# A change to a kernel

A Trainium2 kernel in raw Bass. Each change is traced through the code before it is run; then its result is given, and at the end why.

## The inputs

From the reference program:

~~~python
D_MODEL = 1024
BATCH = 1
SEQ = 1024
DEPTH = 1
N_MIXERS = 3
CHUNK = 64
Q_BLOCK = 128
RMS_EPS = 1e-6
LN_EPS = 1e-5
CONV_WIDTH = D_MODEL
CONV_K = 31
FOX_HEAD_DIM = 64
FOX_HEADS = D_MODEL // FOX_HEAD_DIM
FOX_WIDTH = FOX_HEADS * FOX_HEAD_DIM
SSM_WIDTH = D_MODEL
SSM_GROUP = 16
SSM_GROUPS = SSM_WIDTH // SSM_GROUP
SSM_STATE = 64
DT_MIN = 1e-3
DT_MAX = 1e-1
N_CONV_LAYERS = len(range(0, DEPTH, N_MIXERS))
N_FOX_LAYERS = len(range(1, DEPTH, N_MIXERS))
N_SSM_LAYERS = len(range(2, DEPTH, N_MIXERS))
kernel_name = "interleaved_conv_fox_s5_trunk"
~~~

The reference program's inputs, by name, type and shape:

~~~text
x: float32 [1, 1024, 1024]
norm_g: float32 [1, 1024]
a_w_in: float32 [1, 1024, 3072]
a_conv_w: float32 [1, 31, 1024]
a_conv_b: float32 [1, 1024]
a_ln_g: float32 [1, 1024]
a_ln_b: float32 [1, 1024]
a_w_out: float32 [1, 1024, 1024]
b_w_in: float32 [0, 1024, 4112]
b_f_bias: float32 [0, 16]
b_q_norm: float32 [0, 64]
b_k_norm: float32 [0, 64]
b_w_out: float32 [0, 1024, 1024]
c_w_in: float32 [0, 1024, 2048]
c_log_dt: float32 [0, 64]
c_a_re: float32 [0, 64, 64]
c_a_im: float32 [0, 64, 64]
c_b_re: float32 [0, 64, 64, 16]
c_b_im: float32 [0, 64, 64, 16]
c_c_re: float32 [0, 64, 16, 64]
c_c_im: float32 [0, 64, 16, 64]
c_d: float32 [0, 1024]
c_w_glu: float32 [0, 1024, 1024]
c_b_glu: float32 [0, 1024]
c_w_out: float32 [0, 1024, 1024]
~~~

## The kernel

This version passes the check below. Parts that the changes do not touch are left out, as marked.

~~~python
from contextlib import ExitStack
import concourse.bass as bass
from concourse import mybir
F32 = mybir.dt.float32
F32R = mybir.dt.float32r
ALU = mybir.AluOpType
ACT = mybir.ActivationFunctionType
P = 128
HALF = 512
RMS_EPS = 1e-6
# ... lines 11 to 86 stand in the diff
        def sb(name, shape, dt=F32, into=ctx):
            return into.enter_context(nc.sbuf_tensor(name, shape, dt))
        def sem(name):
            return ctx.enter_context(nc.semaphore(name))
        nat = sb("nat", [P, NT, D])
        x_hi = sb("x_hi", [P, KC, T], F32R)
# ... lines 93 to 99 stand in the diff
        rms = sb("rms", [P, NT])
        half_neg = sb("half_neg", [P, NT])
        stats = sb("stats", [P, NT, KC // 2, 6])
        mean_var = sb("mean_var", [P, NT, 2])
# ... lines 104 to 125 stand in the diff
        consts_in = sem("consts_in")
        xt_in = [[sem(f"xt_in{h}{k}") for k in range(KC)] for h in range(NH)]
        x_in = [sem(f"x_in{t}") for t in range(NT)]
        raw_in = [sem(f"raw_in{i}") for i in range(2)]
        x_sq_in = [sem(f"x_sq_in{t}") for t in range(NT)]
# ... lines 131 to 134 left out
        hn_ready = sem("hn_ready")
        xlo_pool = sem("xlo_pool")
        exponent_ready = sem("exponent_ready")
        pads_ready = sem("pads_ready")
# ... lines 139 to 149 left out
        wlo_ready = sem("wlo_ready")
        unit_ready = {k: sem(f"{k}_ready") for k in "abg"}
# ... lines 152 to 157 stand in the diff
        ct_ready = sem("ct_ready")
        ct_copied = sem("ct_copied")
# ... lines 160 to 170 left out
        vlo_ready = sem("vlo_ready")
        y_ready = sem("y_ready")
        y_added = sem("y_added")
        y_out = sem("y_out")
        PASSES = [(0, 1), (1, 1), (0, 0), (1, 0), (2, 0), (3, 0), (2, 1), (3, 1)]
        PASSES += [(m, h) for m in range(4, NU) for h in range(NH)]
        JOBS = []
# ... lines 178 to 187 stand in the diff
        BANK, USES = {}, [0] * 4
        USE = {}
        for n, job in enumerate(JOBS):
            BANK[job] = n % 4 if n < ROUND4 else NORM_BANKS[(n - ROUND4) % 2]
            USE[job] = USES[BANK[job]]
            USES[BANK[job]] += 1
        CONV_JOBS = [(j, h) for kind, j, h in JOBS if kind == "conv"]
# ... lines 195 to 204 stand in the diff
        def last_bank(piece):
            which, b = LAST_BANKS[piece]
            return (acc if which == A else mm)[:, b, 0:HALF // 2]
        def bank(job):
            return mm[:, BANK[job], :]
        def free(job):
            return bank_free[BANK[job]]
        def wait_bank(pe, job):
            if USE[job]:
                pe.wait_ge(bank_free[BANK[job]], USE[job])
        def arrival(j, h):
# ... lines 216 to 227 stand in the diff
            return slice(n * HALF + piece * HALF // 2, n * HALF + (piece + 1) * HALF // 2)
        def half(h):
            return slice(h * HALF, (h + 1) * HALF)
# ... lines 231 to 234 left out
        def wait_lo(engine, h, k):
            before = [(hh, kk) for hh in range(NH) for kk in range(KC) if (hh, kk) <= (h, k)]
# ... lines 237 to 240 left out
        def _(sp):
# ... lines 242 to 290 left out
        def _(pe):
# ... lines 292 to 298 left out
                    ins = nc.tensor.matmul(bank(("unit", m, h)), w[:, m % 3, k, :], xx[:, k, half(h)],
                                           start=(k == 0 and i == 0), stop=(k == KC - 1 and i == 2))
# ... lines 301 to 325 left out
            def project(m, h):
                pe.wait_ge(wlo_ready, m)
                wait_bank(pe, ("unit", m, h))
                for k in range(KC):
# ... lines 330 to 350 stand in the diff
                pe.wait_ge(norm_dve, TPH // 2 * (h + 1))
                pe.wait_ge(norm_act, TPH // 2 * (h + 1))
                for i in range(TPH):
                    t = TPH * h + i
                    ins = nc.tensor.transpose(bank(("norm", k, h))[:, i * P:(i + 1) * P],
                                              nat[:, t, k * P:(k + 1) * P], ident[:])
                ins.then_inc(nt_ready, 1)
            def out_product(dst, t, n, k, cols=slice(0, HALF)):
                for i, (v, w) in enumerate(terms(x_hi, x_lo, *wo[n, k // 2])):
                    ins = nc.tensor.matmul(dst, v[:, k, t * P:(t + 1) * P], w[:, k % 2, cols],
                                           start=(k == 0 and i == 0), stop=(k == KC - 1 and i == 2))
                return ins
# ... lines 363 to 366 left out
            project_pair()
            for m, h in PASSES[4:]:
# ... lines 369 to 412 stand in the diff
                ins.then_inc(y_ready, 1)
        @block.scalar
        def _(act):
            act.dma_start(chan[:], per_channel).then_inc(consts_in, 16)
            act.dma_start(ident[:], identity).then_inc(consts_in, 16)
# ... lines 418 to 421 left out
            def split_raw(k):
                act.wait_ge(xt_in[1][k], 16)
                nc.scalar.activation(x_hi[:, k, half(1)], nat[:, k, half(1)], ACT.Copy,
                                     scale=norm_g[:, k:k + 1]).then_inc(xhi_raw, 1)
            def split_first(part):
                act.wait_ge(raw_in[0] if part else w0_in, 16)
                ks = slice(part * KC // 2, (part + 1) * KC // 2)
                cols = slice(part * KC * P // 2, (part + 1) * KC * P // 2)
# ... lines 430 to 445 left out
            def count_used(m):
                kind, _ = UNITS[m]
                act.wait_ge(unit_ready[kind], NH * nth(kind, m))
            def read_unit(m, h):
                kind, j = UNITS[m]
                act.wait_ge(unit_ready[kind], arrival(j, h) if kind == "b" else NH * (nth(kind, m) - 1) + h + 1)
                if kind == "b":
                    if j >= 1:
                        act.wait_ge(u_ready, arrival(j - 1, h))
                    nc.scalar.activation(sig[:, h, :], bank(("unit", m, h)), ACT.Sigmoid).then_inc(sig_ready, 1)
                    act.wait_ge(sig_ready, arrival(j, h) - 1)
                    act.sem_inc(free(("unit", m, h)), 1)
# ... lines 458 to 472 stand in the diff
                                     bank(("conv", j, h)).rearrange("p (t c) -> p t c", c=P),
                                     ACT.Copy).then_inc(ct_copied, 1)
                act.wait_ge(ct_copied, CT[j, h])
                act.sem_inc(free(("conv", j, h)), 1)
            def split_wo(r):
                m = NU + r
                n, kp = divmod(r, KC // 2)
                act.wait_ge(raw_in[m % 2], 16 * (m // 2 + 1))
                nc.scalar.activation(wo[n, kp][0][:],
                                     raw[:, m % 2, :].rearrange("p (k n) -> p k n", k=2),
                                     ACT.Copy).then_inc(whi_ready, 1)
            def normalise(h):
                act.wait_ge(shift_ready, h + 1)
                for t in range(TPH * h + TPH // 2, TPH * (h + 1)):
                    nc.scalar.activation(nat[:, t, :], nat[:, t, :], ACT.Identity, scale=rstd[:, t:t + 1],
                                         bias=shift[:, t:t + 1]).then_inc(norm_act, 1)
            def act_norm(k, h):
# ... lines 490 to 496 left out
                act.sem_inc(free(("norm", k, h)), 1)
            def split_v(k, h):
                act.wait_ge(v_ready, KC * h + k + 1)
                part = slice(HALF * h, HALF * (h + 1))
                nc.scalar.activation(x_hi[:, k, part], sgate[:, k, part], ACT.Copy).then_inc(vhi_ready, 1)
# ... lines 502 to 517 left out
            sigmoid_scaled()
            split_w(3)
# ... lines 520 to 586 stand in the diff
                                        ALU.mult).then_inc(diag_ready, 1)
            def make_hn(h, k):
# ... lines 589 to 591 left out
                nc.vector.scalar_tensor_tensor(nat[:, k, half(h)], nat[:, k, half(h)], norm_g[:, k:k + 1],
                                               acc[:, h, :], ALU.mult, ALU.mult).then_inc(hn_ready, 1)
# ... lines 594 to 611 left out
                nc.vector.tensor_copy(sig[:, 1, :], bank(("unit", 0, 1))).then_inc(free(("unit", 0, 1)), 1)
# ... lines 613 to 620 left out
            def conv_in(m, h):
                _, j = UNITS[m]
                dve.wait_ge(unit_ready["a"], arrival(j, h))
                if (j, h) == (0, 1):
                    dve.wait_ge(sig_scaled, 3)
# ... lines 626 to 679 stand in the diff
                dve.wait_ge(ct_copied, need)
                for t in tiles:
                    nc.vector.bn_stats(stats[:, t, g, :], nat[:, t, 2 * g * P:2 * (g + 1) * P]).then_inc(stats_ready, 1)
            def moments(h):
                tiles = range(TPH * h, TPH * (h + 1))
# ... lines 685 to 689 left out
            def normalise(h):
# ... lines 691 to 697 left out
            def gate(k, h):
# ... lines 699 to 705 left out
            def split_v(k, h):
                part = slice(h * HALF, (h + 1) * HALF)
                dve.wait_ge(vhi_ready, KC * h + k + 1)
                nc.vector.tensor_tensor(x_lo[:, k, part], sgate[:, k, part], x_hi[:, k, part].bitcast(F32),
                                        ALU.subtract).then_inc(vlo_ready, 1)
            def add_x(q):
                t, n = OUTPUTS[q]
                dve.wait_ge(x_in[t], 16)
                dve.wait_ge(y_ready, q + 1)
                part = (slice(None), t, slice(n * HALF, (n + 1) * HALF))
                nc.vector.tensor_tensor(nat[part], out_bank(q), nat[part], ALU.add).then_inc(y_added, 1)
            split_first(0)
            dve.wait_ge(consts_in, 32)
            split_raw(0)
            split_first(1)
# ... lines 721 to 726 stand in the diff
            for k in range(KC):
                if k + 1 < KC:
# ... lines 729 to 734 left out
            for k in range(KC):
# ... lines 736 to 739 left out
                    split_x(1, k - 1)
                if k == 5:
# ... lines 742 to 801 stand in the diff
            dve.wait_ge(x_in[t], 16)
# ... lines 803 to 810 stand in the diff
                part = slice(TPH * h, TPH * (h + 1))
                pool.wait_ge(mv_ready, TPH * (h + 1))
                nc.gpsimd.tensor_scalar(var_eps[:, part], mean_var[:, part, 1], 1.0, LN_EPS, ALU.mult,
                                        ALU.add).then_inc(veps_ready, 1)
# ... lines 815 to 829 left out
            def finish_w_lo(m):
                pool.wait_ge(whi_ready, m + 1)
                nc.gpsimd.tensor_tensor(w_lo[:, m % 3, :, :].rearrange("p k n -> p (k n)"), raw[:, m % 2, :],
                                        w_hi[:, m % 3, :, :].rearrange("p k n -> p (k n)").bitcast(F32),
                                        ALU.subtract).then_inc(wlo_ready, 1)
            def finish_wo_lo(r):
                m = NU + r
                pool.wait_ge(whi_ready, m + 1)
# ... lines 838 to 843 stand in the diff
                inverse_rms(t)
            finish_w_lo(2)
            finish_w_lo(3)
# ... lines 847 to 884 stand in the diff
    import concourse.bacc as bacc
    from concourse.bass_utils import run_bass_kernel_spmd
    def arr(name):
        return np.asarray(inputs[name])
# ... lines 889 to 894 stand in the diff
    w_in = w_in.reshape(KC, P, 3, KC, P).transpose(2, 3, 1, 0, 4).reshape(3, KC, P, KC * P)
# ... lines 896 to 910 stand in the diff
~~~

## The check

Each version is built for the chip and then run in the instruction-level simulator with its race detector on. The run must end, and the outputs must be finite and agree with the reference within bounds. A version can fail by a data race, a semaphore race, a deadlock, NaN or inf, wrong values, a read of memory that it has not written, or a refusal by the build. The simulator fills memory that was never written with NaN and refuses most reads of bytes that still belong to an earlier tile.

## Change 1, to the kernel above

~~~diff
--- before.py
+++ after.py
@@ -11,76 +11,69 @@
 LN_EPS = 1e-5
 STAGES = [("ab", 0), ("ab", 1), ("ab", 2), ("ab", 3), ("ab", 4), ("g", 0), ("ab", 5), ("g", 1),
           ("ab", 6), ("g", 2), ("ab", 7), ("g", 3), ("g", 4), ("g", 5), ("g", 6), ("g", 7)]
-TAPS0, TAPS1, TAPS6 = 9, 6, 16
-GPSIMD_PARTS = [(0, (0, 1), range(0, TAPS0)), (1, (0, 1), range(0, TAPS1)),
-                (3, (0, 1), range(0, 31)), (6, (0,), range(0, 31)), (6, (1,), range(0, TAPS6))]
-VECTOR_PARTS = [(0, (0, 1), range(TAPS0, 31)), (1, (0, 1), range(TAPS1, 31)),
-                (2, (0, 1), range(0, 31)), (4, (0, 1), range(0, 31)), (5, (0, 1), range(0, 31)),
-                (7, (0,), range(0, 31)), (7, (1,), range(0, 31)), (6, (1,), range(TAPS6, 31))]
-JOINS = {0: 3, 1: 12}
-TRANSPOSE_LATE = [[], [], [], [(7, 1)], [], [], [], [], [(6, 1)]]
-CONV_TRANSPOSES = {(6, 1): [(0, 0)],
-                   (7, 1): [(0, 1)],
-                   (11, 0): [(1, 0), (1, 1)],
-                   (13, 1): [(2, 0)],
-                   (14, 0): [(2, 1)],
-                   (16, 0): [(4, 0)],
-                   (17, 0): [(4, 1)],
-                   (18, 1): [(3, 0)],
-                   (19, 1): [(3, 1), (5, 0)],
-                   (20, 1): [(5, 1)],
-                   (21, 1): [(6, 0)],
-                   (22, 1): [(7, 0)]}
-STATS_AT = {15: [0], 19: [1], 23: [2]}
-STEPS_BY = [(0, 0, 0), (0, 0, 0), (2, 8, 8), (8, 9, 14), (17, 22, 25), (25, 25, 29), (33, 36, 36), (38, 45, 46),
-            (48, 48, 58), (64, 64, 67), (67, 71, 71), (74, 74, 75), (81, 85, 90), (90, 90, 93), (93, 97, 113),
-            (113, 114, 116), (116, 116, 123), (132, 132, 137), (140, 146, 147), (147, 147, 163),
-            (163, 163, 176), (176, 176, 194), (196, 196, 208), (213, 214, 224)]
-PRODUCTS_BY = [(0, 0), (0, 0), (0, 1), (4, 4), (5, 6), (10, 10), (10, 14), (15, 16), (16, 18), (20, 24),
-               (27, 27), (27, 31), (35, 35), (37, 37), (38, 40), (41, 46), (47, 49), (50, 53), (58, 61),
-               (64, 70), (74, 80), (80, 83), (87, 89), (99, 100)]
-W_LO_AT = [0, 0, 0, 0, 0, 3, 5, 7, 16, 16, 16, 22, 26, 30, 31, 38, 40, 44, 48, 51, 63, 68, 75, 82]
-WO_LO_AT = [(0, 4), (1, 3), (2, 2), (3, 3)]
+POOL_TILES = (1, 4)
+VECTOR_TILES = (0, 2, 3, 5, 6, 7)
+ROUNDS = [(chain, k) for k in range(1, 16) for chain in ("before", "odd", "sum") if (chain, k) != ("before", 15)]
+CONV_TRANSPOSES = {(6, 1): [(0, 0), (0, 1)],
+                   (10, 0): [(2, 0), (2, 1)],
+                   (10, 1): [(1, 0), (1, 1)],
+                   (13, 0): [(3, 0), (3, 1)],
+                   (17, 0): [(5, 0), (5, 1)],
+                   (18, 0): [(4, 0), (4, 1)],
+                   (20, 0): [(6, 0), (6, 1)],
+                   (21, 1): [(7, 0), (7, 1)]}
+STATS_AT = {12: [0], 14: [1], 20: [2]}
+NORM_AT = {(22, 0): (0, 1), (22, 1): (2, 3), (23, 0): (4, 5, 6, 7)}
+STEPS_BY = {2: (0, 0, 7), 3: (7, 14, 30), 4: (30, 30, 47), 5: (47, 48, 48),
+            6: (48, 48, 65), 7: (65, 73, 80), 8: (80, 80, 97), 9: (97, 105, 112),
+            10: (112, 112, 131), 11: (131, 131, 144), 12: (144, 144, 144), 13: (144, 144, 161),
+            14: (161, 161, 179), 15: (179, 186, 192), 16: (192, 192, 208), 17: (208, 208, 227),
+            18: (227, 234, 240), 19: (240, 240, 256), 20: (256, 256, 275), 21: (275, 275, 288),
+            22: (288, 288, 288), 23: (288, 288, 288)}
+FIRSTS_BY = {2: (3, 3), 3: (3, 3), 4: (3, 3), 5: (3, 3),
+             6: (6, 6), 7: (6, 6), 8: (6, 9), 9: (9, 9),
+             10: (9, 9), 11: (9, 9), 12: (9, 9), 13: (12, 12),
+             14: (12, 12), 15: (12, 12), 16: (15, 15), 17: (15, 15),
+             18: (15, 15), 19: (18, 18), 20: (18, 18), 21: (18, 18),
+             22: (18, 18), 23: (18, 18)}
+PRODUCTS_BY = {2: (0, 0), 3: (0, 0), 4: (6, 10), 5: (13, 17),
+               6: (20, 25), 7: (28, 32), 8: (35, 39), 9: (42, 46),
+               10: (47, 47), 11: (54, 58), 12: (61, 65), 13: (68, 73),
+               14: (76, 80), 15: (83, 87), 16: (90, 94), 17: (94, 94),
+               18: (94, 94), 19: (94, 94), 20: (94, 94), 21: (94, 94),
+               22: (94, 94), 23: (94, 94)}
+W_LO_AT = {4: 0, 5: 0, 6: 0, 7: 8, 8: 15, 9: 23, 10: 30, 11: 37, 12: 44, 13: 49,
+           14: 57, 15: 64, 16: 72, 17: 79, 18: 86, 19: 93, 20: 96, 21: 96, 22: 96, 23: 96}
 LAG = 1
 LO_BY_POOL = ((), (0, 1, 5))
 W1_AT = 5
 DIAG_AT = {2: [4], 3: [5, 6], 4: [7]}
 ROWS_AT, SQUARE_AT = (2, 3, 4, 5), (-1, 1, 2, 3)
 SPREAD_AT = (6, 5)
-STEPS_MOMENTS = 0
-STEPS_NORM = (2, 6)
-RSTD_AT = 4
-NORM_AT = 3
-STREAM_STEPS = (0, 0, 3, 3, 3, 2, 3, 3, 2)
-STREAM_PRODUCTS = (0, 0, 2, 1, 0, 1, 0, 0, 0)
-WO_HI_AT = {1: 1, 2: 2, 4: 3, 6: 4, 7: 5}
 def gated_conv_layer(nc, x, x_t, w_in, w_out, per_channel, identity, out):
     T, D = x.shape
     NT, KC = T // P, D // P
-    TAPS = per_channel.shape[1] // KC - 4
-    PAD = TAPS - 1
+    HT = (per_channel.shape[1] // KC - 4) // 2
+    PAD = HT - 1
     NH = T // HALF
     TPH = HALF // P
     UNITS = [m for kind, j in STAGES for m in ([("b", j), ("a", j)] if kind == "ab" else [("g", j)])]
     NU = len(UNITS)
     PART = {"a": 0, "b": 1, "g": 2}
-    AHEAD = 2
-    STEPS = [(j, halves, k) for j, halves, taps in VECTOR_PARTS for k in [*taps, "join"]]
-    STEPS[-1:] = [(6, (1,), "even"), (6, (1,), "odd")]
-    for j, at in JOINS.items():
-        STEPS.insert([n for n, (i, _, _) in enumerate(STEPS) if i == j + 1][at], (j, (0, 1), "gpsimd"))
-    FIRST_TAP = {(j, h): taps[0] for j, halves, taps in VECTOR_PARTS for h in halves}
-    STEP_END = {(j, h): n + 1 for n, (j, halves, _) in enumerate(STEPS) for h in halves}
-    VECTOR_TILES = [j for j, halves, _ in VECTOR_PARTS if 0 in halves]
-    GPSIMD_TILES = sorted({j for j, _, _ in GPSIMD_PARTS})
-    PRODUCTS = [(j, halves, k) for j, halves, taps in GPSIMD_PARTS for k in taps]
-    PRODUCT_END = {(j, h): n + 1 for n, (j, halves, _) in enumerate(PRODUCTS) for h in halves}
-    SUM_OF, SUM_END = [], {}
-    for i, (j, halves, taps) in enumerate(GPSIMD_PARTS):
-        base = len(SUM_OF) - i
-        SUM_OF += [base + max(k, 1) for k in taps]
-        SUM_END.update({(j, h): SUM_OF[-1] for h in halves})
-    LATE = [jh for tiles in TRANSPOSE_LATE for jh in tiles]
+    Q = HALF // 2
+    STEPS = [(j, *step) for j in VECTOR_TILES for step in [("both", 0), *ROUNDS, ("less", 0), ("y_odd", 0), ("y_even", 0)]]
+    STEP = {step: n + 1 for n, step in enumerate(STEPS)}
+    STEP_END = {j: STEP[j, "y_even", 0] for j in VECTOR_TILES}
+    FIRSTS = [(j, chain) for j in VECTOR_TILES for chain in ("odd", "before", "sum")]
+    FIRST = {first: n + 1 for n, first in enumerate(FIRSTS)}
+    SUMS = [(j, *step) for j in POOL_TILES for step in [("both", 0), *ROUNDS, ("less", 0), ("y_odd", 0), ("y_even", 0)]]
+    SUM = {step: n + 1 for n, step in enumerate(SUMS)}
+    SUM_END = {j: SUM[j, "y_even", 0] for j in POOL_TILES}
+    PRODUCTS = [(j, chain, k) for j in POOL_TILES
+                for chain, k in [("odd", 0), ("before", 0), ("sum", 0), *ROUNDS]]
+    PRODUCT = {product: n + 1 for n, product in enumerate(PRODUCTS)}
+    PRODUCT_END = {j: PRODUCT[j, "sum", HT - 1] for j in POOL_TILES}
+    SLOTTED = [product for product in PRODUCTS if product[2] > 0]
     NWO = NH * KC // 2
     ctx = ExitStack()
     with ctx:
@@ -93,7 +86,7 @@
         x_lo = sb("x_lo", [P, KC, T], F32R)
         sgate = sb("sgate", [P, KC, T])
         raw = sb("raw", [P, 2, KC * P])
-        chan = sb("chan", [P, KC * (TAPS + 4)])
+        chan = sb("chan", [P, KC * (2 * HT + 4)])
         ident = sb("ident", [P, P])
         ones = sb("ones", [P, P])
         mean_sq = sb("mean_sq", [P, NT])
@@ -104,22 +97,25 @@
         var_eps = sb("var_eps", [P, NT])
         rstd = sb("rstd", [P, NT])
         shift = sb("shift", [P, NT])
-        conv_w = chan[:, 0:KC * TAPS].rearrange("p (j k) -> p j k", k=TAPS)
+        w_sum = sb("w_sum", [P, KC, HT])
+        bias_twice = sb("bias_twice", [P, KC])
+        w_even = chan[:, 0:KC * HT].rearrange("p (j k) -> p j k", k=HT)
+        w_odd = chan[:, KC * HT:2 * KC * HT].rearrange("p (j k) -> p j k", k=HT)
         conv_b, ln_g, ln_b, norm_g = (
-            chan[:, KC * (TAPS + i):KC * (TAPS + i + 1)] for i in range(4))
+            chan[:, KC * (2 * HT + i):KC * (2 * HT + i + 1)] for i in range(4))
         sig = sb("sig", [P, 2, HALF])
         first = ExitStack()
         with first:
             w_hi = sb("w_hi", [P, 3, KC, P], F32R, first)
             w_lo = sb("w_lo", [P, 3, KC, P], F32R, first)
-            u = sb("u", [P, 4, PAD + T], F32, first)
-            dconv = sb("dconv", [P, T], F32, first)
-            pconv = sb("pconv", [P, 2, T], F32, first)
-            prod = sb("prod", [P, 3, T], F32, first)
+            u = sb("u", [P, 4, 3, PAD + HALF], F32, first)
+            before = sb("before", [P, 1 + HALF], F32, first)
+            dconv = sb("dconv", [P, 2, HALF], F32, first)
+            pool_before = sb("pool_before", [P, 1 + HALF], F32, first)
+            pconv = sb("pconv", [P, 2, HALF], F32, first)
+            prod = sb("prod", [P, 4, HALF], F32, first)
         wo = {}
-        for n, kp in [(0, 0), (0, 1), (0, 2), (0, 3), (1, 2), (1, 3), (1, 0), (1, 1)]:
-            if (n, kp) == (1, 0):
-                sb("space", [P, 4 * PAD])
+        for n, kp in [(1, 1), (1, 2), (1, 3), (0, 0), (0, 1), (0, 2), (0, 3), (1, 0)]:
             wo[n, kp] = [sb(f"wo_{part}{n}{kp}", [P, 2, HALF], F32R) for part in ("hi", "lo")]
         acc = ctx.enter_context(nc.psum_tensor("acc", [P, 4, HALF], F32))
         mm = ctx.enter_context(nc.psum_tensor("mm", [P, 4, HALF], F32))
@@ -152,6 +148,8 @@
         bank_free = [sem(f"bank_free{i}") for i in range(4)]
         sig_ready = sem("sig_ready")
         u_ready = sem("u_ready")
+        taps_ready = sem("taps_ready")
+        firsts_ready = sem("firsts_ready")
         steps_done = sem("steps_done")
         prod_ready = sem("prod_ready")
         sums_done = sem("sums_done")
@@ -178,10 +176,8 @@
         for m, h in PASSES:
             JOBS += [("unit", m, h)]
             JOBS += [("conv", *jh) for jh in CONV_TRANSPOSES.get((m, h), [])]
+            JOBS += [("norm", k, 0) for k in NORM_AT.get((m, h), ())]
         ROUND4 = len(JOBS)
-        for k in range(KC + 1):
-            JOBS += [("norm", k, 0)] if k < KC else []
-            JOBS += [("conv", *jh) for jh in TRANSPOSE_LATE[k]]
         JOBS += [("norm", k, 1) for k in range(KC)]
         NORM_BANKS = [ROUND4 % 4, (ROUND4 + 1) % 4]
         OTHERS = [(ROUND4 + 2) % 4, (ROUND4 + 3) % 4]
@@ -195,10 +191,9 @@
         CT = {jh: n + 1 for n, jh in enumerate(CONV_JOBS)}
         OUTPUTS = [(t, n) for h in range(NH) for n in range(D // HALF) for t in range(TPH * h, TPH * (h + 1))]
         A, M = "acc", "mm"
-        OUT_BANK = [(A, 0), (A, 2), (M, OTHERS[0]), (M, OTHERS[1]), (A, 1), (A, 3), (A, 0), (A, 2),
-                    (M, OTHERS[0]), (M, OTHERS[1]), (M, NORM_BANKS[0]), (M, NORM_BANKS[1]),
-                    (A, 1), (A, 3), (A, 0), (A, 2)]
-        LAST_BANKS = [OUT_BANK[-1], (M, OTHERS[0])]
+        ROUND6 = [(A, 0), (A, 1), (A, 2), (A, 3), (M, OTHERS[0]), (M, OTHERS[1])]
+        OUT_BANK = [ROUND6[q % 6] for q in range(NH * NT)]
+        LAST_BANKS = [OUT_BANK[-1], ROUND6[NH * NT % 6]]
         def out_bank(q):
             which, b = OUT_BANK[q]
             return (acc if which == A else mm)[:, b, :]
@@ -216,12 +211,22 @@
             return NH * j + h + 1 if j else NH - h
         def nth(kind, m):
             return sum(k == kind for k, _ in UNITS[:m + 1])
-        def gpsimd_slot(j):
-            return (GPSIMD_TILES.index(j) + 1) % 2
-        def columns(halves):
-            return slice(HALF * halves[0], HALF * (halves[-1] + 1))
-        def u_in(j, halves, k):
-            return u[:, j % 4, k + HALF * halves[0]:k + HALF * (halves[-1] + 1)]
+        def chain_in(j, chain, k):
+            lane, first = {"before": (0, k + 1), "odd": (1, k), "sum": (2, k)}[chain]
+            return u[:, j % 4, lane, first:first + HALF]
+        def tap(j, chain, k):
+            return {"before": w_odd, "odd": w_even, "sum": w_sum}[chain][:, j, k:k + 1]
+        def bias(j, chain):
+            return {"before": 0.0, "odd": conv_b[:, j:j + 1], "sum": bias_twice[:, j:j + 1]}[chain]
+        def chain_use(j, chain):
+            return 3 * VECTOR_TILES.index(j) + ("before", "odd", "sum").index(chain)
+        def chain_bank(j, chain):
+            return acc[:, chain_use(j, chain) % 4, :]
+        def last_step_on(j, chain):
+            return STEP[(j, "before", HT - 2) if chain == "before" else (j, "odd", HT - 1) if chain == "odd"
+                        else (j, "less", 0)]
+        def pool_sum(chain):
+            return pool_before[:, 1:1 + HALF] if chain == "before" else pconv[:, 1 if chain == "odd" else 0, :]
         def terms(hi1, lo1, hi2, lo2):
             return ((hi1, hi2), (hi1, lo2), (lo1, hi2))
         def last_columns(n, piece):
@@ -330,21 +335,17 @@
                     if (m, h) == (2, 1):
                         wait_lo(pe, h, k)
                     unit_terms(m, h, k)
-                    if (m, h, k) == (NU - 1, 1, NORM_AT):
-                        for kk in range(AHEAD):
-                            transpose_norm(kk, 0)
             def transpose_conv(j, h):
                 wait_bank(pe, ("conv", j, h))
-                if (j, h) in STEP_END:
-                    pe.wait_ge(steps_done, STEP_END[j, h])
-                    src = dconv[:, :] if (j, h) != (6, 1) else pconv[:, gpsimd_slot(j), :]
+                if j in STEP_END:
+                    pe.wait_ge(steps_done, STEP_END[j])
                 else:
-                    pe.wait_ge(sums_done, SUM_END[j, h])
-                    src = pconv[:, gpsimd_slot(j), :]
+                    pe.wait_ge(sums_done, SUM_END[j])
+                src = dconv if j in STEP_END else pconv
                 for i in range(TPH):
-                    t = TPH * h + i
+                    start = Q * h + P * (i % 2)
                     ins = nc.tensor.transpose(bank(("conv", j, h))[:, i * P:(i + 1) * P],
-                                              src[:, t * P:(t + 1) * P], ident[:])
+                                              src[:, i // 2, start:start + P], ident[:])
                 ins.then_inc(ct_ready, 1)
             def transpose_norm(k, h):
                 wait_bank(pe, ("norm", k, h))
@@ -369,44 +370,36 @@
                 project(m, h)
                 for jh in CONV_TRANSPOSES.get((m, h), []):
                     transpose_conv(*jh)
-            pe.wait_ge(steps_done, STEP_END[7, 0])
-            for b in OTHERS:
-                pe.wait_ge(bank_free[b], USES[b])
-            for k in range(KC + AHEAD):
-                if AHEAD <= k < KC:
+                for k in NORM_AT.get((m, h), ()):
                     transpose_norm(k, 0)
-                if k >= AHEAD:
-                    pe.wait_ge(vlo_ready, k - AHEAD + 1)
-                    pe.wait_ge(wlo_ready, NU + (k - AHEAD) // 2)
+            pe.wait_ge(steps_done, len(STEPS))
+            for k in range(KC + 1):
+                if k < KC:
+                    pe.wait_ge(vlo_ready, k + 1)
+                    pe.wait_ge(wlo_ready, NU + k // 2)
                     for q in range(TPH):
-                        ins = out_product(out_bank(q), *OUTPUTS[q], k - AHEAD)
-                        if k == KC + AHEAD - 1:
+                        ins = out_product(out_bank(q), *OUTPUTS[q], k)
+                        if k == KC - 1:
                             ins.then_inc(y_ready, 1)
-                for jh in TRANSPOSE_LATE[k] if k < KC else []:
-                    transpose_conv(*jh)
-            for jh in TRANSPOSE_LATE[KC]:
-                transpose_conv(*jh)
+                if k > 0:
+                    transpose_norm(k - 1, 1)
             for q in range(TPH, NH * NT - 1):
                 if OUT_BANK[q] in OUT_BANK[:q]:
-                    before = max(i for i in range(q) if OUT_BANK[i] == OUT_BANK[q])
-                    pe.wait_ge(y_added, before + 1)
-                elif OUT_BANK[q][0] == M:
+                    earlier = max(i for i in range(q) if OUT_BANK[i] == OUT_BANK[q])
+                    pe.wait_ge(y_added, earlier + 1)
+                else:
                     b = OUT_BANK[q][1]
                     pe.wait_ge(bank_free[b], USES[b])
-                else:
-                    pe.wait_ge(steps_done, len(STEPS))
                 for k in range(KC):
                     if q == TPH:
                         pe.wait_ge(wlo_ready, NU + (KC + k) // 2)
                     if q == 2 * TPH:
                         pe.wait_ge(vlo_ready, KC + k + 1)
                     ins = out_product(out_bank(q), *OUTPUTS[q], k)
-                    if q in (6, 7) and k % 2:
-                        transpose_norm(4 * (q - 6) + k // 2, 1)
                 ins.then_inc(y_ready, 1)
             for piece in range(2):
-                before = max(i for i in range(NH * NT - 1) if OUT_BANK[i] == LAST_BANKS[piece])
-                pe.wait_ge(y_added, before + 1)
+                earlier = max(i for i in range(NH * NT - 1) if OUT_BANK[i] == LAST_BANKS[piece])
+                pe.wait_ge(y_added, earlier + 1)
                 for k in range(KC):
                     ins = out_product(last_bank(piece), *OUTPUTS[-1], k,
                                       slice(piece * HALF // 2, (piece + 1) * HALF // 2))
@@ -458,15 +451,35 @@
                 else:
                     nc.scalar.activation(sgate[:, j, h * HALF:(h + 1) * HALF], bank(("unit", m, h)),
                                          ACT.Silu).then_inc(free(("unit", m, h)), 1)
+            def first_tap(n):
+                j, chain = FIRSTS[n]
+                act.wait_ge(u_ready, NH * (j + 1))
+                if chain == "sum":
+                    act.wait_ge(steps_done, STEP[j, "both", 0])
+                use = chain_use(j, chain)
+                if use < 4:
+                    act.wait_ge(hn_ready, NH * KC)
+                else:
+                    earlier = divmod(use - 4, 3)
+                    act.wait_ge(steps_done, last_step_on(VECTOR_TILES[earlier[0]], ("before", "odd", "sum")[earlier[1]]))
+                nc.scalar.activation(chain_bank(j, chain), chain_in(j, chain, 0), ACT.Identity,
+                                     scale=tap(j, chain, 0), bias=bias(j, chain)).then_inc(firsts_ready, 1)
             def product(n):
-                j, halves, k = PRODUCTS[n]
+                j, chain, k = PRODUCTS[n]
                 if k == 0:
                     act.wait_ge(u_ready, NH * (j + 1))
-                if n >= 3:
-                    act.wait_ge(sums_done, SUM_OF[n - 3])
-                nc.scalar.activation(prod[:, n % 3, 0:HALF * len(halves)], u_in(j, halves, k), ACT.Identity,
-                                     scale=conv_w[:, j, k:k + 1],
-                                     bias=conv_b[:, j:j + 1] if k == 0 else 0.0).then_inc(prod_ready, 1)
+                    if chain == "sum":
+                        act.wait_ge(sums_done, SUM[j, "both", 0])
+                    if j != POOL_TILES[0]:
+                        act.wait_ge(ct_ready, max(CT[POOL_TILES[POOL_TILES.index(j) - 1], h] for h in range(NH)))
+                    dst = pool_sum(chain)
+                else:
+                    slot = SLOTTED.index((j, chain, k))
+                    if slot >= 4:
+                        act.wait_ge(sums_done, SUM[SLOTTED[slot - 4]])
+                    dst = prod[:, slot % 4, :]
+                nc.scalar.activation(dst, chain_in(j, chain, k), ACT.Identity, scale=tap(j, chain, k),
+                                     bias=bias(j, chain) if k == 0 else 0.0).then_inc(prod_ready, 1)
             def copy_conv(j, h):
                 act.wait_ge(ct_ready, CT[j, h])
                 nc.scalar.activation(nat[:, TPH * h:TPH * (h + 1), j * P:(j + 1) * P],
@@ -520,67 +533,55 @@
             read_unit(0, 0)
             for k in range(KC):
                 split_x(1, k)
-            made, last_product = 0, len(PRODUCTS) - sum(STREAM_PRODUCTS)
+            act.wait_ge(taps_ready, 2)
+            made, begun = 0, 0
             for m in range(2, NU):
                 if m + 2 < NU:
                     split_w(m + 2)
                 for h in range(NH):
                     for jh in CONV_TRANSPOSES.get((m - 1, h), []):
                         copy_conv(*jh)
-                while made < min(PRODUCTS_BY[m][0], last_product):
-                    product(made)
-                    made += 1
-                if UNITS[m][0] != "a":
-                    read_unit(m, 0)
-                while made < min(PRODUCTS_BY[m][1], last_product):
-                    product(made)
-                    made += 1
-                if m == NU - 1:
-                    normalise(0)
-                    count_used(NU - 2)
-                    act.wait_ge(u_ready, NH * KC)
-                    split_wo(0)
-                    while made < last_product:
+                for h in range(NH):
+                    while begun < FIRSTS_BY[m][h]:
+                        first_tap(begun)
+                        begun += 1
+                    while made < PRODUCTS_BY[m][h]:
                         product(made)
                         made += 1
-                    act_norm(0, 0)
-                    split_v(0, 0)
-                if UNITS[m][0] != "a":
-                    read_unit(m, 1)
-            count_used(NU - 1)
-            act.wait_ge(prod_ready, PRODUCT_END[1, 1])
-            act.wait_ge(steps_done, STEP_END[5, 1])
-            for k in range(KC + 1):
-                if 0 < k < KC:
-                    act_norm(k, 0)
-                for jh in TRANSPOSE_LATE[k] if k < KC else []:
-                    copy_conv(*jh)
-                if k > 1:
-                    split_v(k - 1, 0)
-                if k == {r: n for n, r in WO_HI_AT.items()}[4]:
-                    act.wait_ge(sums_done, SUM_OF[-1])
-                if k in WO_HI_AT:
-                    split_wo(WO_HI_AT[k])
-                for _ in range(STREAM_PRODUCTS[k]):
-                    product(made)
-                    made += 1
-            assert made == len(PRODUCTS)
-            for jh in TRANSPOSE_LATE[KC]:
-                copy_conv(*jh)
-            for r in range(6, NWO):
-                split_wo(r)
-            normalise(1)
+                    if m == NU - 2 and h == 0:
+                        act.wait_ge(steps_done, len(STEPS))
+                        act.wait_ge(sums_done, len(SUMS))
+                        act.wait_ge(ct_ready, len(CONV_JOBS))
+                        split_wo(0)
+                        normalise(0)
+                        split_wo(1)
+                        normalise(1)
+                    if UNITS[m][0] != "a":
+                        read_unit(m, h)
+                    for k in NORM_AT.get((m, h), ()):
+                        act_norm(k, 0)
+            assert made == len(PRODUCTS) and begun == len(FIRSTS)
+            for k in range(KC):
+                split_v(k, 0)
+                if k in (1, 3, 5):
+                    split_wo(2 + k // 2)
             for k in range(KC + 1):
                 if k < KC:
                     act_norm(k, 1)
                 if k > 0:
                     split_v(k - 1, 1)
+                if k == 0:
+                    count_used(NU - 1)
+                if k in (0, 2, 4):
+                    split_wo(5 + k // 2)
         @block.vector
         def _(dve):
             nc.vector.memset(ones[:], 1.0).then_inc(ones_ready, 1)
             nc.vector.memset(half_neg[:], -0.5).then_inc(exponent_ready, 1)
-            nc.vector.memset(u[:, :, 0:PAD], 0.0).then_inc(pads_ready, 1)
-            dve.wait_ge(pads_ready, 1)
+            nc.vector.memset(u[:, :, :, 0:PAD], 0.0).then_inc(pads_ready, 1)
+            nc.vector.memset(before[:, 0:1], 0.0).then_inc(pads_ready, 1)
+            nc.vector.memset(pool_before[:, 0:1], 0.0).then_inc(pads_ready, 1)
+            dve.wait_ge(pads_ready, 3)
             def rms_diagonal(t):
                 dve.wait_ge(rms_ready, t + 1)
                 nc.vector.tensor_scalar(diag(t // TPH, t % TPH), ident[:], rms[:, t:t + 1], None,
@@ -626,54 +627,44 @@
                 else:
                     dve.wait_ge(sig_ready, arrival(j, h) - 1)
                 if j >= 4:
-                    if (j - 4, 1) in STEP_END:
-                        dve.wait_ge(steps_done, STEP_END[j - 4, 1])
-                    if (j - 4, 1) in PRODUCT_END:
-                        dve.wait_ge(prod_ready, PRODUCT_END[j - 4, 1])
-                nc.vector.tensor_tensor(u[:, j % 4, PAD + h * HALF:PAD + (h + 1) * HALF], bank(("unit", m, h)),
-                                        sig[:, h, :], ALU.mult).then_inc(u_ready, 1)
+                    if j - 4 in STEP_END:
+                        dve.wait_ge(steps_done, STEP[j - 4, "sum", HT - 1])
+                    else:
+                        dve.wait_ge(prod_ready, PRODUCT_END[j - 4])
+                nc.vector.tensor_tensor(u[:, j % 4, 0:2, PAD + h * Q:PAD + (h + 1) * Q],
+                                        bank(("unit", m, h)).rearrange("p (s q) -> p s q", q=Q),
+                                        sig[:, h, :].rearrange("p (s q) -> p s q", q=Q), ALU.mult).then_inc(u_ready, 1)
                 dve.wait_ge(u_ready, arrival(j, h))
                 dve.sem_inc(free(("unit", m, h)), 1)
             def step(n):
-                j, halves, k = STEPS[n]
-                cols = columns(halves)
-                even, odd = (acc[:, b + halves[0]:b + halves[-1] + 1, :].rearrange("p a b -> p (a b)")
-                             for b in (0, 2))
-                if k in ("even", "odd"):
-                    dve.wait_ge(steps_done, n)
-                    dve.wait_ge(sums_done, SUM_END[j, 1])
-                    both = pconv[:, gpsimd_slot(j), cols]
-                    nc.vector.tensor_tensor(both, even if k == "even" else odd, both, ALU.add).then_inc(steps_done, 1)
-                    return
-                if k in ("join", "gpsimd"):
-                    dve.wait_ge(steps_done, n)
-                    other = even
-                    if k == "gpsimd":
-                        dve.wait_ge(sums_done, SUM_END[j, 1])
-                        other = pconv[:, gpsimd_slot(j), cols]
-                    nc.vector.tensor_tensor(dconv[:, cols], other, dconv[:, cols], ALU.add).then_inc(steps_done, 1)
-                    return
-                begin = FIRST_TAP[j, halves[0]]
-                if k == begin:
+                j, chain, k = STEPS[n]
+                if chain == "both":
                     dve.wait_ge(u_ready, NH * (j + 1))
-                if n == 0:
-                    dve.wait_ge(hn_ready, NH * KC)
-                if n >= 2:
-                    dve.wait_ge(steps_done, n if k == begin else n - 1)
-                w = conv_w[:, j, k:k + 1]
-                dst = odd if k % 2 else even
-                if k == 0:
-                    ins = nc.vector.tensor_scalar(dst, u_in(j, halves, k), w, conv_b[:, j:j + 1], ALU.mult, ALU.add)
-                elif k < begin + 2:
-                    ins = nc.vector.tensor_scalar(dst, u_in(j, halves, k), w, None, ALU.mult)
+                    ins = nc.vector.tensor_tensor(u[:, j % 4, 2, PAD:], u[:, j % 4, 0, PAD:], u[:, j % 4, 1, PAD:], ALU.add)
+                elif chain == "y_odd":
+                    dve.wait_ge(steps_done, STEP[j, "odd", HT - 1])
+                    ins = nc.vector.tensor_tensor(dconv[:, 1, :], dconv[:, 1, :], before[:, 1:1 + HALF], ALU.add)
+                elif chain == "less":
+                    dve.wait_ge(steps_done, STEP[j, "sum", HT - 1])
+                    ins = nc.vector.tensor_tensor(dconv[:, 0, :], chain_bank(j, "sum"), dconv[:, 1, :], ALU.subtract)
+                elif chain == "y_even":
+                    dve.wait_ge(steps_done, STEP[j, "less", 0])
+                    ins = nc.vector.tensor_tensor(dconv[:, 0, :], dconv[:, 0, :], before[:, 0:HALF], ALU.subtract)
                 else:
-                    running = dst
-                    if k == TAPS - 2 and (j, halves) != (6, (1,)):
-                        dst = dconv[:, cols]
-                        before = VECTOR_TILES[:VECTOR_TILES.index(j)]
-                        if before:
-                            dve.wait_ge(ct_ready, max(CT[before[-1], h] for h in halves))
-                    ins = nc.vector.scalar_tensor_tensor(dst, u_in(j, halves, k), w, running, ALU.mult, ALU.add)
+                    if k == 1:
+                        dve.wait_ge(firsts_ready, FIRST[j, chain])
+                    else:
+                        dve.wait_ge(steps_done, STEP[j, chain, k - 1])
+                    dst = chain_bank(j, chain)
+                    if (chain, k) == ("before", HT - 2):
+                        dst = before[:, 1:1 + HALF]
+                    if (chain, k) == ("odd", HT - 1):
+                        dst = dconv[:, 1, :]
+                        if j != VECTOR_TILES[0]:
+                            earlier = VECTOR_TILES[VECTOR_TILES.index(j) - 1]
+                            dve.wait_ge(ct_ready, max(CT[earlier, h] for h in range(NH)))
+                    ins = nc.vector.scalar_tensor_tensor(dst, chain_in(j, chain, k), tap(j, chain, k),
+                                                         chain_bank(j, chain), ALU.mult, ALU.add)
                 ins.then_inc(steps_done, 1)
             def take_stats(g, tiles=range(NT)):
                 need = max(CT[j, tiles[-1] // TPH] for j in (2 * g, 2 * g + 1))
@@ -721,6 +712,8 @@
             for k in range(1, KC):
                 split_raw(k)
             copy_gate()
+            nc.vector.tensor_tensor(w_sum[:], w_even, w_odd, ALU.add).then_inc(taps_ready, 1)
+            nc.vector.tensor_tensor(bias_twice[:], conv_b, conv_b, ALU.add).then_inc(taps_ready, 1)
             for t in range(TPH):
                 rms_diagonal(t)
             make_hn(0, 0)
@@ -742,60 +735,41 @@
                     conv_in(1, 0)
             if not by_pool(1, KC - 1):
                 split_x(1, KC - 1)
-            total = len(STEPS)
-            done, last_step = 0, total - sum(STREAM_STEPS) - sum(STEPS_NORM) - STEPS_MOMENTS
+            dve.wait_ge(taps_ready, 2)
+            done = 0
             for m in range(2, NU):
-                while done < min(STEPS_BY[m][0], last_step):
+                while done < STEPS_BY[m][0]:
                     step(done)
                     done += 1
                 if m > 2 and UNITS[m - 1][0] == "a":
                     conv_in(m - 1, 1)
-                while done < min(STEPS_BY[m][1], last_step):
+                while done < STEPS_BY[m][1]:
                     step(done)
                     done += 1
                 if UNITS[m][0] == "a":
                     conv_in(m, 0)
-                while done < min(STEPS_BY[m][2], last_step):
+                while done < STEPS_BY[m][2]:
                     step(done)
                     done += 1
                 for g in STATS_AT.get(m, []):
                     take_stats(g)
-            for _ in range(STEPS_MOMENTS):
-                step(done)
-                done += 1
-            moments(0)
-            for _ in range(STEPS_NORM[0]):
-                step(done)
-                done += 1
-            normalise(0)
-            for _ in range(STEPS_NORM[1]):
-                step(done)
-                done += 1
-            gate(0, 0)
-            split_v(0, 0)
-            for k in range(KC + 1):
-                if 0 < k < KC:
-                    gate(k, 0)
-                if k > 1:
-                    split_v(k - 1, 0)
-                for _ in range(STREAM_STEPS[k]):
-                    step(done)
-                    done += 1
-            while done < total:
-                step(done)
-                done += 1
-            moments(1)
-            normalise(1)
-            for q in range(6):
-                add_x(q)
+            assert done == len(STEPS)
+            for h in range(NH):
+                moments(h)
+                normalise(h)
+            for k in range(KC - 1):
+                gate(k, 0)
+            for k in range(KC - 2):
+                split_v(k, 0)
+            gate(KC - 1, 0)
+            for k in range(KC - 2, KC):
+                split_v(k, 0)
             for k in range(KC + 1):
                 if k < KC:
                     gate(k, 1)
                 if k > 0:
                     split_v(k - 1, 1)
-                if k == 4:
-                    add_x(6)
-            for q in range(7, NH * NT - 1):
+            for q in range(NH * NT - 1):
                 add_x(q)
             q = NH * NT - 1
             t, n = OUTPUTS[q]
@@ -803,8 +777,7 @@
             for piece in range(2):
                 dve.wait_ge(y_ready, q + 1 + piece)
                 cols = last_columns(n, piece)
-                nc.vector.tensor_tensor(nat[:, t, cols], last_bank(piece),
-                                        nat[:, t, cols], ALU.add).then_inc(y_added, 1)
+                nc.vector.tensor_tensor(nat[:, t, cols], last_bank(piece), nat[:, t, cols], ALU.add).then_inc(y_added, 1)
         @block.gpsimd
         def _(pool):
             def inverse_deviation(h):
@@ -838,6 +811,26 @@
                 hi, lo = wo[divmod(r, KC // 2)]
                 nc.gpsimd.tensor_tensor(lo[:], raw[:, m % 2, :].rearrange("p (k n) -> p k n", k=2), hi[:].bitcast(F32),
                                         ALU.subtract).then_inc(wlo_ready, 1)
+            def add_up(n):
+                j, chain, k = SUMS[n]
+                if chain == "both":
+                    pool.wait_ge(u_ready, NH * (j + 1))
+                    ins = nc.gpsimd.tensor_tensor(u[:, j % 4, 2, PAD:], u[:, j % 4, 0, PAD:], u[:, j % 4, 1, PAD:], ALU.add)
+                elif chain == "less":
+                    pool.wait_ge(sums_done, SUM[j, "sum", HT - 1])
+                    ins = nc.gpsimd.tensor_tensor(pconv[:, 0, :], pconv[:, 0, :], pconv[:, 1, :], ALU.subtract)
+                elif chain == "y_odd":
+                    pool.wait_ge(sums_done, SUM[j, "less", 0])
+                    ins = nc.gpsimd.tensor_tensor(pconv[:, 1, :], pconv[:, 1, :], pool_before[:, 1:1 + HALF], ALU.add)
+                elif chain == "y_even":
+                    ins = nc.gpsimd.tensor_tensor(pconv[:, 0, :], pconv[:, 0, :], pool_before[:, 0:HALF], ALU.subtract)
+                else:
+                    pool.wait_ge(prod_ready, PRODUCT[j, chain, k])
+                    if k > 1:
+                        pool.wait_ge(sums_done, SUM[j, chain, k - 1])
+                    ins = nc.gpsimd.tensor_tensor(pool_sum(chain), pool_sum(chain),
+                                                  prod[:, SLOTTED.index((j, chain, k)) % 4, :], ALU.add)
+                ins.then_inc(sums_done, 1)
             pool.wait_ge(exponent_ready, 1)
             finish_w_lo(1)
             for t in range(NT):
@@ -847,38 +840,17 @@
             for k in range(KC):
                 if by_pool(1, k):
                     finish_x_lo(1, k)
-            n, p, due, due_wo = 0, 0, 4, 0
-            for j, halves, taps in GPSIMD_PARTS:
-                dst = pconv[:, gpsimd_slot(j), columns(halves)]
-                i = GPSIMD_TILES.index(j)
-                if i >= 2:
-                    held = (GPSIMD_TILES[i - 2], halves[-1])
-                    if held in STEP_END:
-                        pool.wait_ge(steps_done, STEP_END[held])
-                    else:
-                        pool.wait_ge(ct_ready, CT[held])
-                for k in taps:
-                    while due < NU and p >= W_LO_AT[due]:
-                        finish_w_lo(due)
-                        due += 1
-                    if len(PRODUCTS) - p == RSTD_AT:
-                        inverse_deviation(0)
-                    while due_wo < len(WO_LO_AT) and len(PRODUCTS) - p <= WO_LO_AT[due_wo][1]:
-                        finish_wo_lo(WO_LO_AT[due_wo][0])
-                        due_wo += 1
-                    if k > 0:
-                        pool.wait_ge(prod_ready, p + 1)
-                        if k > 1:
-                            pool.wait_ge(sums_done, n)
-                        width = slice(0, HALF * len(halves))
-                        nc.gpsimd.tensor_tensor(dst, prod[:, (p - 1) % 3, width] if k == 1 else dst,
-                                                prod[:, p % 3, width], ALU.add).then_inc(sums_done, 1)
-                        n += 1
-                    p += 1
-            for r in range(due_wo, 6):
-                finish_wo_lo(r)
-            inverse_deviation(1)
-            for r in range(6, NWO):
+            due = 4
+            for n, (j, chain, k) in enumerate(SUMS):
+                while due < NU and n >= W_LO_AT[due]:
+                    finish_w_lo(due)
+                    due += 1
+                add_up(n)
+            for m in range(due, NU):
+                finish_w_lo(m)
+            for h in range(NH):
+                inverse_deviation(h)
+            for r in range(NWO):
                 finish_wo_lo(r)
 def kernel(**inputs):
     import numpy as np
@@ -889,6 +861,7 @@
     x = arr("x")[0]
     T, D = x.shape
     KC = D // P
+    x = x.reshape(T // HALF, HALF // 2, 2, D).transpose(0, 2, 1, 3).reshape(T, D)
     x_t = x.T.reshape(KC, P, T // HALF, HALF).transpose(2, 0, 1, 3)
     w_in, w_out = arr("a_w_in")[0], arr("a_w_out")[0]
     conv_w = arr("a_conv_w")[0]
@@ -896,15 +869,19 @@
     w_out = w_out.reshape(KC // 2, 2, P, D // HALF, HALF).transpose(3, 0, 2, 1, 4)
     def by_channel(v):
         return v.reshape(KC, P).T
+    def taps(v):
+        v = np.pad(v, ((0, (1 + len(conv_w)) // 2 - len(v)), (0, 0)))
+        return v.reshape(-1, KC, P).transpose(2, 1, 0).reshape(P, -1)
     per_channel = np.concatenate(
-        [conv_w.reshape(-1, KC, P).transpose(2, 1, 0).reshape(P, -1)]
+        [taps(conv_w[0::2]), taps(conv_w[1::2])]
         + [by_channel(arr(n)[0]) for n in ("a_conv_b", "a_ln_g", "a_ln_b", "norm_g")], axis=1)
     arrays = {k: np.ascontiguousarray(v) for k, v in {
         "x": x, "x_t": x_t, "w_in": w_in, "w_out": w_out, "per_channel": per_channel,
         "identity": np.eye(P, dtype=np.float32)}.items()}
-    nc = bacc.Bacc("TRN2", target_bir_lowering=False, num_devices=1)
+    nc = bacc.Bacc("TRN2", target_bir_lowering=False, num_devices=1, dynamic_dma_scratch_size=1024)
     aps = [nc.dram_tensor(k, v.shape, F32, kind="ExternalInput").ap() for k, v in arrays.items()]
     out = nc.dram_tensor("y", [T, D], F32, kind="ExternalOutput").ap()
     gated_conv_layer(nc, *aps, out)
     r = run_bass_kernel_spmd(nc, [arrays], core_ids=[0])
-    return r.results[0]["y"].reshape(1, T, D)
+    y = r.results[0]["y"].reshape(T // HALF, 2, HALF // 2, D).transpose(0, 2, 1, 3)
+    return y.reshape(1, T, D)
~~~

### Trace

1. Hunks in diff order.
- Constants: tap splits become POOL_TILES, VECTOR_TILES and ROUNDS; the schedules are rewritten.
- Setup: HT=16 and PAD=15, with new STEPS, FIRSTS, SUMS, PRODUCTS maps.
- SBUF: `chan` grows; w_sum, bias_twice, before, pool_before are new; u, dconv, pconv, prod are reshaped; the wo order changes.
- Semaphores: taps_ready, firsts_ready.
- JOBS, OUT_BANK, LAST_BANKS; helpers chain_in, tap, bias, chain_bank.
- TensorE: transpose source and tail. ScalarE: first_tap, product, tail. VectorE: memsets, conv_in, step, w_sum, tail. GpSimd: add_up, tail.
- Host: even/odd row permutation, tap packing, scratch size 1024.

2. Does the algebra hold? Host rows per half are 256 evens, then 256 odds. `u[:, j % 4, 0:2, PAD + h * Q:...]` puts evens in lane 0 and odds in lane 1. With y[t]=Σw[k]u[t-30+k], odd output 2i+1 needs we[m]·uo[i-15+m] plus wo[m]·ue[i-14+m]. Lane index i+m is chain "odd" (first=k) and i+m+1 is "before" (first=k+1). Even output is the sum chain, minus odd, minus the before value at i-1. `before[:, 0:HALF]` supplies that shift; column 0 is a memset zero, correct because ue[-15..-1]=0. The bias is 2b-b=b. Odd taps number 15, padded to 16, and ("before",15) is dropped. The largest read is first=15, ending at 527=PAD+HALF. Values agree.

3. Do transposes and output match? `start = Q * h + P * (i % 2)`, `src[:, i // 2, ...]`: h=1, i=2 reads odds from 256, which is row tile 6 of the permuted x. The result is inverted by reshape(2,2,256,D).transpose. Closed.

4. Space. `first` was 24576+16864+4096+8192+12288=66016. Now 24576+25296+2052+4096+2052+4096+8192=70360, above wo's 65536. Named large tensors: 4·32768+8192+1024+4096+1152+70360=215896; statistics, w_sum and the rest add about 2 KB. The Trainium skill gives 229376 active bytes minus 16384 descriptor scratch, which would be 212992. The scratch is now requested as 1024, leaving 228352. About 10 KB is free, so this fits. Printed DMAs are on ACT; the SP ones are omitted.

5. Is wo laid over live bytes? (1,1),(1,2),(1,3) cover w_hi and w_lo at 0..24576. (0,0) starts at 24576, exactly u; (0,3) and (1,0) cover before, dconv, pool_before, pconv and the start of prod. ScalarE waits steps_done 288, sums_done 96 and every ct_ready before split_wo(0). Rows r=5..7 follow count_used(23). Low parts follow whi_ready. Closed.

6. VectorE chains. Each tile has 1+44+3=48 steps. Tile 0: step 1 "both"; k=1 waits firsts_ready; k>1 waits its own predecessor. "less" waits sum 15 (45), covering odd 15 (44). y_odd overwrites dconv[1], which "less" reads, without waiting for it. Is that a hazard? It is write-after-read on one engine; the stale-data warning on the skill's VectorE page concerns read-after-write. y_even waits "less" and reads `before`, settled at step 42 or so. Likely closed.

7. Reuse of dconv: odd 15 waits ct_ready for the previous vector tile, before the first dconv write. `before` is overwritten after before 13 of the next tile, past the old y_even.

8. PSUM banks. chain_use is 0,1,2 for tile 0 and 3,4,5 for tile 2. Use 4 goes to bank 0 and waits tile 0's before 14; use 5 goes to bank 1 and waits odd 15; use 6 waits tile 0's "less". Use below 4 waits hn_ready 16. Use 17 waits use 13. ScalarE never enters a bank VectorE still reads. Each scalar_tensor_tensor has one PSUM tensor input and fp32 output, legal.

9. GpSimd. SUMS is 96 long, PRODUCTS 94. ScalarE writes the k=0 product directly into pconv or pool_before; add_up k=1 waits prod_ready for a later product. Slot reuse at slot 4 waits the sum of slot 0. Tile 4 waits ct_ready of tile 1, whose transpose waited sums_done 48, so y_even's read is over. No PSUM operand reaches GpSimd. w_sum is guarded by taps_ready 2.

10. Slot reuse of u. j=4 waits steps 45 (tile 0), j=5 waits product 47, j=7 waits 141. The new lane 2 write follows u_ready, so old readers on ScalarE and GpSimd are covered. Pads stay zero.

11. Deadlock, early: ScalarE at m=2 runs first_tap(2), waiting steps_done 1. VectorE issues step 0 in its third batch of m=2, needing only u_ready 2. Fine. GpSimd runs finish_w_lo(6) before add_up(0); split_w(6) is at ScalarE's m=4 start, before product "sum",0.

12. Middle: finish_w_lo(7) at n=8 needs 7 slotted products, total 10, made by m=4. finish_w_lo(8) at 15 needs 17, made at m=5. finish_w_lo(12) at 44 needs 46, made at m=9. finish_w_lo(14) at 57 needs 58, made at m=11. finish_w_lo(19) at 93 needs 94, made at m=16. In the other direction, m=7 products need sum 26 while GpSimd only blocks at 30. Closed.

13. Transposes against schedules: tile 0 at (6,1) needs 48, reached by m=5; tile 2 at (10,0) needs 96, reached at m=8; tile 3 at (13,0) needs 144, at m=12; tile 7 at (21,1) needs 288, at m=21. Around (10,0), conv (1,1) takes conv (2,0)'s bank; ScalarE's m=11 start copies (2,0) first, needing only unit (10,1), already issued. Stats at 12, 14, 20 need copies made at 11, 14, 19.

14. Tail. JOBS before ROUND4: 48+16+8=72, so NORM_BANKS are 0,1 and OTHERS 2,3. At m=22 ScalarE waits on transposes through (21,1), earlier than unit (22,0). GpSimd finishes w_lo(23), then inverse_deviation 0 and 1, matching VectorE's moments and normalise order. gate(7,0) comes after split_v(5,0); ScalarE's split_v(7,0) is later still, no cycle. q=4,5 wait for all bank_free; q=6 waits y_added 1. The last pieces wait y_added 10 and 11. y_ready reaches 17 as VectorE expects.

15. The bodies of act_norm, gate, diag and the SP queue are left out; printed callers keep their order of counts (all h=0 before h=1).

16. Weighing: no fault found. The riskiest new access is ScalarE seeding a PSUM bank used by VectorE; `act.wait_ge(steps_done, last_step_on(...))` closes it. The hand schedule is next in risk, and its counts close. The forecast is a pass, with residual risk in omitted lines.

Verdict before the run: it passes the check (chance of passing: 84 in 100).

### Result

The version passed the check.

## Why change 1 passed

A near version deadlocked:

~~~text
DeadlockException: Deadlock detected!
simulate(): machine quiescent with 52 timeline(s) still parked — deadlock:
  core 0 I-1007: parked on SemWait { wait: SyncWait { sync_type: semaphore, id: 158, ant_name: Some("bank_free0"), wait_mode: sem_ge_imm, wait_value: Some(9), wait_reg: None }, receive_overhead_ns: 29 }
  core 0 I-1024: parked on Devic
~~~

From that version to this one:

~~~diff
--- before.py
+++ after.py
@@ -25,9 +25,9 @@
 STATS_AT = {12: [0], 14: [1], 20: [2]}
 NORM_AT = {(22, 0): (0, 1), (22, 1): (2, 3), (23, 0): (4, 5, 6, 7)}
-STEPS_BY = {2: (0, 0, 0), 3: (0, 14, 14), 4: (30, 30, 30), 5: (30, 48, 48),
-            6: (48, 48, 48), 7: (48, 73, 73), 8: (80, 80, 80), 9: (80, 105, 105),
-            10: (112, 112, 112), 11: (112, 112, 112), 12: (112, 144, 144), 13: (144, 144, 144),
-            14: (144, 144, 144), 15: (144, 186, 186), 16: (192, 192, 192), 17: (192, 192, 192),
-            18: (192, 234, 234), 19: (240, 240, 288), 20: (288, 288, 288), 21: (288, 288, 288),
+STEPS_BY = {2: (0, 0, 7), 3: (7, 14, 30), 4: (30, 30, 47), 5: (47, 48, 48),
+            6: (48, 48, 65), 7: (65, 73, 80), 8: (80, 80, 97), 9: (97, 105, 112),
+            10: (112, 112, 131), 11: (131, 131, 144), 12: (144, 144, 144), 13: (144, 144, 161),
+            14: (161, 161, 179), 15: (179, 186, 192), 16: (192, 192, 208), 17: (208, 208, 227),
+            18: (227, 234, 240), 19: (240, 240, 256), 20: (256, 256, 275), 21: (275, 275, 288),
             22: (288, 288, 288), 23: (288, 288, 288)}
 FIRSTS_BY = {2: (3, 3), 3: (3, 3), 4: (3, 3), 5: (3, 3),
~~~

The easiest place to break is the hand-timed loop between ScalarE and VectorE. For tile 5, ScalarE's m=13 issues `first_tap` up to `FIRSTS_BY` 12. Its "sum" seed waits `steps_done` for `STEP[5, "both", 0]`, which is 145. VectorE must therefore issue step 145 without needing anything ScalarE does later.

In this version `STEPS_BY[13]` is (144, 144, 161). Step 145 goes out at m=13, before the `take_stats(1)` of m=14. It needs only `u_ready` 12, so ScalarE continues.

In the near version rows 13 and 14 stop at 144 and step 145 first comes in row 15. Before that, `take_stats(1)` waits `ct_copied` for tiles 2 and 3. Tile 3's copies are ScalarE's work at the start of m=14, behind the blocked seed. Each engine then waits on the other.

The message fits. Counting `JOBS`, unit (14,0) is n=36, on bank 0 with USE 9, so its `wait_bank` asks `bank_free0` for 9. The ninth release is that of unit (13,0), done by `read_unit(13, 0)` after the stuck `first_tap`. That I-1007 is this TensorE wait is likely; the message prints no engine and is cut off. The deciding rule comes from the code: in-order queues and these wait values.

The trace in hindsight. The forecast was right. Steps 8 to 14 closed banks, slots, products, transposes and the tail with counts that hold, except one row number in step 13. But step 11 checked only `first_tap(2)` against the step schedule, and step 13 checked the stats without asking whether ScalarE could reach the m=14 copies past its m=13 seed. That was the live risk; steps 49, 97, 145, 193 and 241 went untested. Step 6 is false in one number: "settled at step 42 or so"; before 14 is step 41. Step 13 is also false in one number: it has tile 3's step 144 reached at m=12, but `STEPS_BY[11]` is (131, 131, 144), so it is reached at m=11, which is earlier and harmless. No other false number was found. Step 15 rested on left-out bodies. The pass settles the deadlock and space doubts for this check only; nothing was run on a chip.

To carry over. When a hand-written issue schedule is changed, check for every tile that the step another engine's seed waits on is issued before any wait on work which that engine does after the seed.
